# A change to a kernel

A Trainium2 kernel in raw Bass. Each change is traced through the code before it is run; then its result is given, and at the end why.

## The inputs

From the reference program:

~~~python
D_MODEL = 1024
BATCH = 1
SEQ = 512
DEPTH = 2
HEAD_DIM = 64
MIX_WIDTH = D_MODEL
A_HEADS = 4
DIFF_QK_DIM = HEAD_DIM // 2
DIFF_V_DIM = HEAD_DIM
B_HEADS = 6
C_HEADS = 6
DILATED_PATTERNS = ((128, 1), (512, 4), (2048, 16))
Q_BLOCK = 128
ROPE_THETA = 10000.0
D_FF = 2816
CONV_WIDTH = 3
NORM_EPS = 1e-6
SUBLN_EPS = 1e-5
FORGET_BIAS_INIT = 4.0
A_Q = A_HEADS * 2 * DIFF_QK_DIM
A_K = A_HEADS * 2 * DIFF_QK_DIM
A_V = A_HEADS * DIFF_V_DIM
B_W = B_HEADS * HEAD_DIM
C_W = C_HEADS * HEAD_DIM
IN_COLS = A_Q + A_K + A_V + 3 * B_W + 3 * C_W + C_HEADS
DEPTH_2 = 1
CHUNK = 64
N_MEM = 256
D_MIX = D_MODEL
D_RNN = D_MIX // 2
D_ATT = D_MIX - D_RNN
N_RNN_BLOCKS = 8
RNN_BLOCK = D_RNN // N_RNN_BLOCKS
CONV_WIDTH_2 = 4
RG_LRU_C = 8.0
N_ATT_HEADS = 8
ATT_HEAD_DIM = D_ATT // N_ATT_HEADS
LEFT_CHUNKS = 8
BAND = (LEFT_CHUNKS + 1) * CHUNK
REL_CLIP = 128
N_XHEADS = 4
XHEAD_DIM = D_MODEL // N_XHEADS
N_GROUPS = 4
EXPERTS_PER_GROUP = 8
N_EXPERTS = N_GROUPS * EXPERTS_PER_GROUP
def setup_inputs(seed=0):
    out = dict(first_inputs(seed))
    for name, value in second_inputs(seed + 1).items():
        if name != "x":
            out[name + "_2"] = value
    return out
def setup_inputs(seed=0):
    import zlib
    import numpy as np
    out = dict(_drawn_inputs(seed))
    spreads = {}
    factors = {'g_attn': 3.802,
     'subln_g': 3.404,
     'g_mlp': 3.593,
     'conv_b': 3.867,
     'rnn_ba_2': 8.0,
     'rnn_bx_2': 4.858,
     'gn_att_w_2': 3.18,
     'ln2_w_2': 8.0,
     'mem_norm_w_2': 8.0,
     'router_group_b_2': 64.0,
     'router_expert_b_2': 38.352,
     'final_norm_w_2': 7.772,
     'ln3_w_2': 8.0}
    for name, (base, spread) in spreads.items():
        noise = np.random.default_rng([zlib.crc32(name.encode()), seed]).standard_normal(out[name].shape)
        drawn = base * np.exp(spread * noise) if base else spread * noise
        out[name] = jnp.asarray(drawn.astype(out[name].dtype))
    for name, factor in factors.items():
        out[name] = (out[name] * factor).astype(out[name].dtype)
    return out
~~~

## The kernel

This version passes the check below. Parts that the changes do not touch are left out, as marked.

~~~python
import math
from contextlib import ExitStack
import numpy as np
import concourse.bass as bass
from concourse import mybir
P = 128
T = 512
NT = T // P
D = 1024
KD = D // P
DEPTH = 2
HD = 64
# ... lines 13 to 36 left out
BLOCKS = EXPERTS + OVER
PAD_ROW = 4096
TURN = (0, 1, 2, None, 3, 4, None, 5, 6, 7)
TURNS = len(TURN)
SPARE = {q: n for n, q in enumerate(q for q in range(TURNS) if TURN[q] is None)}
COLUMN = [EXPERTS + len(SPARE) * (b // TURNS) + SPARE[b % TURNS] if TURN[b % TURNS] is None else 8 * (b // TURNS) + TURN[b % TURNS] for b in range(BLOCKS)]
# ... lines 43 to 127 left out
def build(nc, a):
    with ExitStack() as ctx:
# ... lines 130 to 136 left out
        hT, arena, S, tmp, kc = [sb(n, shape) for n, shape in shared.items()]
# ... lines 138 to 200 left out
        psum = ctx.enter_context(nc.psum_tensor("bank", [P, 8, 512], F32))
        bank = [psum[:, i, :] for i in range(8)]
# ... lines 203 to 232 left out
        eg, ea, eaT = hT[:, 4, :], hT[:, 5, :], hT[:, 6, :].rearrange("p (k c) -> p k c", k=4)
# ... lines 234 to 242 left out
        names = """consts_in tables_in mod_copied x_in rows_in small_in w6_in mod_in0 mod_in1 mod_in2 mod_in3 mod_in4 mod_in5 mod_in6 mod_in7
# ... lines 244 to 253 left out
            in0_done in1_done silu_e act_e actT_turned actT_ready down0_done down1_done y0_ready y1_ready y_out0 y_out1 y_got0 y_got1 y_got2
# ... lines 255 to 305 left out
        def next_layer(l):
            return nc.s_assert_within(l + 1, 1, DEPTH - 1, skip_runtime_bounds_check_because="the branch is taken for l < DEPTH - 1 only")
# ... lines 308 to 311 left out
        def _(sp):
# ... lines 313 to 441 left out
            def load_turn(g, q, parts):
                g, q = g + q // TURNS, q % TURNS
                if TURN[q] is None:
# ... lines 445 to 447 left out
                    with sp.If(has_rows > 0):
                        for m in parts:
                            for half in range(2):
                                sp.wait_ge(s[f"in{half}_done" if m < 2 else f"down{half}_done"], g * TURNS + q)
                            load_part(e, TURN[q - 1] % 2, m, f"w_o{m}")
                else:
                    e, slot = g * 8 + TURN[q], TURN[q] % 2
                    was = q - 1
                    while TURN[was] is None or TURN[was] % 2 != slot:
                        if TURN[was] is None and TURN[was - 1] % 2 == slot:
                            break
                        was -= 1
                    for m in parts:
                        for half in range(2):
                            sp.wait_ge(s[f"in{half}_done" if m < 2 else f"down{half}_done"], g * TURNS + (was + 1))
# ... lines 463 to 471 left out
            for g in range(BLOCKS // TURNS - 1):
                for q in range(3, TURNS + 3):
                    load_turn(g, q, (0, 1))
                    load_turn(g, q - 1, (2,))
            for q in range(3, TURNS - 1):
                load_turn(BLOCKS // TURNS - 1, q, (0, 1))
                load_turn(BLOCKS // TURNS - 1, q - 1, (2,))
            load_turn(BLOCKS // TURNS - 1, TURNS - 2, (2,))
            load_turn(BLOCKS // TURNS - 1, TURNS - 1, (0, 1, 2))
            for par in range(2):
                sp.wait_ge(s[f"y_out{par}"], 16 * (BLOCKS // 2))
# ... lines 483 to 489 left out
        def _(pe):
# ... lines 491 to 535 left out
            def feature_half(b, w, j, src, width=T, before=None):
                for k in range(KD):
                    if before is not None:
# ... lines 539 to 547 left out
            def proj_half(b, i, j, lo, between=None):
                for k in range(KD):
                    ins = proj_mm(b, i, k, j, lo(k), k == 0, k == KD - 1)
                    if k == KD // 2 - 1 and between is not None:
# ... lines 552 to 560 left out
            def proj_token(b, i, j, lo, between=None):
                for t in range(2):
                    if t and between is not None:
# ... lines 564 to 605 left out
            def attention(jobs, U, N, J, Q, scores, lows=None, copied=None, beside=None):
                n = len(jobs)
                tile0 = tiles_before(jobs)
                for j in range(n + LAG + 1):
# ... lines 610 to 613 left out
                    if beside is not None:
                        beside(j)
                    if LAG <= j < n + LAG:
                        jj = j - LAG
                        if jj == 0 and copied is not None:
# ... lines 619 to 627 left out
                    if j >= LAG + 1:
# ... lines 629 to 631 left out
                        if qb == 0 and g >= 4:
                            pe.wait_ge(s["o_copied"], Q + (g // 2 - 1))
                            if lows is not None and g >= 8:
# ... lines 635 to 880 left out
            def to_x(i0, first, lo, arrived, chunk=None):
                for d in range(KD):
# ... lines 883 to 885 left out
                    if d >= 2:
                        pe.wait_ge(s["x_updated"], first + d - 1)
                        proj_half(bank[d % 2], i, j, lo).then_inc(s["tiles_done"], 1)
                        if chunk is not None:
# ... lines 890 to 894 left out
                if chunk is not None:
# ... lines 896 to 981 left out
            def turn_act(b):
                pe.wait_ge(s["act_e"], b * 2 + 2)
                if b and TURN[(b - 1) % TURNS] is None:
                    pe.wait_ge(s["actT_ready"], b)
                for k in range(4):
                    ins = nc.tensor.transpose(bank[6][:, k * P:(k + 1) * P], ea[:, k:k + D_EXP - 3:4], ident)
                ins.then_inc(s["actT_turned"], 1)
            def expert_weights(slot, m):
                return ering[:, 3 * (1 - slot) + m, :].rearrange("p (k n) -> p k n", k=4 if m == 2 else KD)
            def gate_up(par, slot, half):
                up0, gate0 = (0, SUB) if half == 0 else (SUB, 0)
                for k in range(KD):
                    x = xsT[:, par, k, half * SUB:(half + 1) * SUB]
                    mm(bank[half][gate0:gate0 + SUB, :], x, expert_weights(slot, 0)[:, k, :], start=k == 0, stop=k == KD - 1)
                    ins = mm(bank[half][up0:up0 + SUB, :], x, expert_weights(slot, 1)[:, k, :], start=k == 0, stop=k == KD - 1)
                ins.then_inc(s[f"in{half}_done"], 1)
            def down(par, slot, half):
                for k in range(4):
                    x = eaT[:, k, half * SUB:(half + 1) * SUB]
                    for c in range(2):
                        ins = mm(bank[2 + half][c * SUB:(c + 1) * SUB, :], x, expert_weights(slot, 2)[:, k, c * T:(c + 1) * T], start=k == 0, stop=k == 3)
                ins.then_inc(s[f"down{half}_done"], 1)
            def second_half(flag, work, par, slot, done):
                with pe.If(flag > 0):
                    work(par, slot, 1)
                with pe.Else():
                    pe.sem_inc(s[done], 1)
            def expert_in(g, q, first=False):
                g, q = g + q // TURNS, q % TURNS
                b, par = g * TURNS + q, q % 2
                if TURN[q] is None:
                    o, slot = g * len(SPARE) + SPARE[q], TURN[q - 1] % 2
                    has_rows = pe.value_load(blkU[0:1, bass.ds(o, 1)], min_val=0, max_val=1)
                    i, n = q % XS, g * (TURNS // XS) + q // XS
                    pe.wait_ge(s[f"xe_in{i}"], n * 16 + 16)
                    pe.wait_ge(s["act_e"], b * 2)
                    with pe.If(has_rows > 0):
# ... lines 1019 to 1022 left out
                        gate_up(par, slot, 0)
                        gate_up(par, slot, 1)
# ... lines 1025 to 1028 left out
                else:
                    e, slot = g * 8 + TURN[q], TURN[q] % 2
# ... lines 1031 to 1034 left out
                    for m in range(2):
                        pe.wait_ge(s[f"w_e{3 * slot + m}"], g * 64 + (16 * (TURN[q] // 2) + 16))
                    gate_up(par, slot, 0)
                    second_half(more, gate_up, par, slot, "in1_done")
            def expert_out(g, q, first=False):
                g, q = g + q // TURNS, q % TURNS
                b, par = g * TURNS + q, q % 2
                if TURN[q] is None:
                    o, slot = g * len(SPARE) + SPARE[q], TURN[q - 1] % 2
# ... lines 1044 to 1046 left out
                    with pe.If(has_rows > 0):
                        turn_act(b)
                        pe.wait_ge(s["actT_ready"], b + 1)
                        pe.wait_ge(s["w_o2"], o * 16 + 16)
                        down(par, slot, 0)
                        down(par, slot, 1)
                    with pe.Else():
                        pe.sem_inc(s["actT_turned"], 1)
                        pe.sem_inc(s["down0_done"], 1)
                        pe.sem_inc(s["down1_done"], 1)
                else:
                    e, slot = g * 8 + TURN[q], TURN[q] % 2
                    more = pe.value_load(blkM[0:1, bass.ds(e, 1)], min_val=0, max_val=1)
                    pe.wait_ge(s["actT_ready"], b + 1)
# ... lines 1061 to 1063 left out
                    pe.wait_ge(s[f"w_e{3 * slot + 2}"], g * 64 + (16 * (TURN[q] // 2) + 16))
                    down(par, slot, 0)
                    second_half(more, down, par, slot, "down1_done")
            def expert_turn(g, q, first=False, last=False):
                b = g * TURNS + q
# ... lines 1069 to 1074 left out
                if TURN[(q - 1) % TURNS] is not None:
                    turn_act(b - 1)
                if TURN[q % TURNS] is None:
                    pe.wait_ge(s["xeT_ready"], b + 1)
                if TURN[(q + 1) % TURNS] is not None:
                    turn_rows((q + 1) % XS, g * (TURNS // XS) + (q + 1) // XS)
# ... lines 1081 to 1089 left out
            for g in range(BLOCKS // TURNS - 1):
                for q in range(2, TURNS + 2):
                    expert_turn(g, q)
            for q in range(2, TURNS):
                expert_turn(BLOCKS // TURNS - 1, q, last=q == TURNS - 1)
            turn_act(BLOCKS - 1)
            expert_out(BLOCKS // TURNS - 1, TURNS - 1)
# ... lines 1097 to 1114 left out
        def _(act):
# ... lines 1116 to 1120 left out
            def norm_sum(n, before, b=7, also=None):
                for k in range(KD):
                    if also is not None:
# ... lines 1124 to 1134 left out
            def norm_hi(k, hn0):
                act.wait_ge(s["hn_ready"], hn0 + (k + 1))
                af(hT_r[:, k, :], hn[:, k % 2, :], ACT.Copy).then_inc(s["h_ready"], 1)
            def attention(jobs, U, N, J, out, after=None, tail=None):
# ... lines 1139 to 1141 left out
                for j in range(n + LAG + 1):
                    if j < n:
# ... lines 1144 to 1148 left out
                        if after is not None:
                            after(jobs[j])
                    if LAG <= j < n + LAG:
                        jj = j - LAG
                        w = (jobs[jj][3] + 1) * P
                        for tile in range(tile0[jj], tile0[jj + 1]):
# ... lines 1155 to 1157 left out
                            af(turned(tile)[:, 0:w], bank[4 + tile % 2][:, 0:w], ACT.Copy).then_inc(s["pt_ready"], 1)
                    if j >= LAG + 2 and last_of_pair(jobs[j - LAG - 2]):
                        pair = jobs[j - LAG - 2][2] // 2
                        act.wait_ge(s["pv_done"], J + (j - LAG - 1))
                        af(out(pair), bank[6 + pair % 2][:, :], ACT.Copy).then_inc(s["o_copied"], 1)
                if tail is not None:
# ... lines 1164 to 1166 left out
                af(out(pair), bank[6 + pair % 2][:, :], ACT.Copy).then_inc(s["o_copied"], 1)
            def early(l, n):
                if 2 <= n < EARLY + 2:
# ... lines 1170 to 1174 left out
                    af(turned(job % 2)[:, 0:w], bank[4][:, 0:w], ACT.Copy).then_inc(s["pt_ready"], 1)
# ... lines 1176 to 1181 left out
            def split_hi(l, n):
# ... lines 1183 to 1186 left out
                for piece in range(n_pieces(i)):
                    af(w_hi[i % 2][piece], w_slot(arena, i, piece), ACT.Copy).then_inc(s["hi_ready"], 1)
            def proj_split(l, i):
# ... lines 1190 to 1197 left out
                for piece in range(2):
                    af(proj_hi(i, piece), proj_lo(arena, i, piece), ACT.Copy).then_inc(s["hi_ready"], 1)
            def proj_split2(i):
# ... lines 1201 to 1207 left out
                for piece in range(2):
                    af(proj_hi(i, piece), proj_lo(arena, i, piece), ACT.Copy).then_inc(s["hi_ready"], 1)
            def mod_copy(done, b, dst):
                act.wait_ge(s["mod_used"], done)
                af(dst, b[:, :], ACT.Copy).then_inc(s["mod_copied"], 1)
            def gated_split_hi(l, f):
                act.wait_ge(s["act_ready"], l * FT + (f + 1))
                af(gated_hi[:, f % FH, :], gated_full[:, f % FH, :], ACT.Copy).then_inc(s["gated_hi"], 1)
# ... lines 1216 to 1224 left out
            af(toep[:, 0, :], bank[0][:, :], ACT.Copy).then_inc(s["mod_copied"], 1)
            with act.Fori(0, DEPTH) as l:
# ... lines 1227 to 1231 left out
                af(wfz_r[:, 0, :, :], wfz[:, :, :], ACT.Copy).then_inc(s["fz_hi"], 1)
                proj_split(l, 1)
                for h in range(2 * IN_SLOTS):
# ... lines 1235 to 1241 left out
                    if h in ROPE:
# ... lines 1243 to 1246 left out
                        af(raw[:, r % 2, :], b[:, :], ACT.Copy, scale=scale).then_inc(s["acc_copied"], 1)
                    elif h in QK_OF:
                        af(qk[:, QK_OF[h], :], b[:, :], ACT.Copy, scale=-HD ** -0.5 if h < 17 else 1.0).then_inc(s["acc_copied"], 1)
                    else:
                        c, t = V_OF[h - h % 2] * P, 2 * (h % 2)
                        af(v[:, t:t + 2, c:c + 2 * P], b[:, :].rearrange("p (t c) -> p t c", t=2), ACT.Copy).then_inc(s["acc_copied"], 1)
# ... lines 1253 to 1263 left out
                for pair in range(2):
                    act.wait_ge(s["pv_done"], l * len(JOBS) + EARLY // 2 * (pair + 1))
                    af(hT[:, pair, :], early_bank(pair)[:, :], ACT.Copy).then_inc(s["o_copied"], 1)
# ... lines 1267 to 1271 left out
                for t in range(2):
                    act.wait_ge(s["sub_done"], l * 2 + (t + 1))
                    af(hT_r[:, t, :], sub_dev(t), ACT.Copy).then_inc(s["sub_hi"], 1)
# ... lines 1275 to 1283 left out
                for n in range(MLP_SLOTS):
# ... lines 1285 to 1295 left out
                    af(gpad[:, f % 2, 2:T + 2], bank[4 * hh + 2 * (f % 2) + 1][:, :], ACT.Copy).then_inc(s["gpad_ready"], 1)
# ... lines 1297 to 1312 left out
            for k in range(KD):
                act.wait_ge(s["x_updated"], 48 + k + 1)
                af(hT_r[:, k, :], xT[:, k, :], ACT.Copy, scale=pc2[:, E_LN1 + k:E_LN1 + k + 1]).then_inc(s["h_ready"], 1)
# ... lines 1316 to 1323 left out
            for k in range(KD):
                act.wait_ge(s["mem_turned"], k + 1)
                af(memT[:, k, :], bank[2 + k // 2][:, k % 2 * NMEM:(k % 2 + 1) * NMEM], ACT.Copy, scale=pc2[:, E_MEM + k:E_MEM + k + 1]).then_inc(s["mem_ready"], 1)
# ... lines 1327 to 1331 left out
            for h in range(2 * IN2):
                if h >= 16:
# ... lines 1334 to 1338 left out
                    for t in range(2):
                        ins = af(v[:, t0 + t, c:c + 2 * P], bank[h % 2][:, t * 2 * P:(t + 1) * 2 * P], ACT.Copy, scale=token_rs[:, t0 + t:t0 + t + 1])
# ... lines 1341 to 1347 left out
                if h == 2 * IN2 - 3:
                    for k in range(2):
                        af(mem_hi[:, 2 * k:2 * k + 2, :], mem_full[:, 2 * k:2 * k + 2, :], ACT.Copy).then_inc(s["mem_ready"], 1)
# ... lines 1351 to 1383 left out
            def take_key(h):
                act.wait_ge(s["tiles_done"], tiles(L, 2 * XK_AT + h + 1))
                af(xk[:, h, :], bank[h % 2][:, 0:NMEM], ACT.Copy).then_inc(s["acc_copied"], 1)
            def group_hi(grp):
                for k in range(CT):
                    act.wait_ge(s["g_ready"], CT * grp + k + 1)
                    af(hT_r[:, CT * grp + k, :], S[:, k, :], ACT.Copy).then_inc(s["h_ready"], 1)
# ... lines 1391 to 1403 left out
            take_key(5)
            proj_split2(OUT_AT)
            group_hi(1)
            take_key(6)
            take_key(7)
            proj_split2(OUT_AT + 1)
            def beside_out2(k):
                if k in (0, 3, 6):
                    proj_split2(OUT_AT + 2 + k // 3)
            norm_sum(7, 64, also=beside_out2)
            proj_split2(XV_AT + 1)
            for h in range(8):
                act.wait_ge(s["tiles_done"], tiles(L, 2 * XV_AT + h + 1))
                c = h // 2 * QUARTER
                af(xv[:, h % 2, c:c + QUARTER], bank[h % 2][:, 0:QUARTER], ACT.Copy).then_inc(s["acc_copied"], 1)
                if h % 2:
                    norm_hi(h - 1, 4 * KD)
                    norm_hi(h, 4 * KD)
                    proj_split2(XV_AT + (h + 1) // 2 + 1)
            for h in range(8):
                act.wait_ge(s["tiles_done"], tiles(L, 2 * XQ_AT + h + 1))
                af(xq[:, h, :], bank[h % 2][:, :], ACT.Copy).then_inc(s["acc_copied"], 1)
                if h % 2:
                    proj_split2(XQ_AT + (h + 1) // 2 + 1)
            U, J, G = L * UNITS + UNITS2, L * PTILES + PTILES2, L * len(JOBS) + len(JOBS2)
            n = XHEADS * NT
            for j in range(n + 4):
                if j < n:
                    act.wait_ge(s["max_ready"], U + j + 1)
                    if j >= NS:
                        act.wait_ge(s["t_done"], J + j - NS + 1)
                    af(S[:, j % NS, 0:NMEM], bank[j % NS][:, 0:NMEM], ACT.Exp, scale=XDIM ** -0.5, bias=mx[:, 1, j % 8:j % 8 + 1],
                       accum_out=mx[:, 2, j % 8:j % 8 + 1]).then_inc(s["exp_done"], 1)
                if 2 <= j < n + 2:
                    jj = j - 2
                    g, qb = divmod(jj, NT)
                    act.wait_ge(s["t_done"], J + jj + 1)
                    if qb == 0 and g >= 2:
                        act.wait_ge(s["pv_done"], G + g - 1)
                    af(PTx[:, g % 2, 0:2, qb * P:(qb + 1) * P], bank[4 + jj % 2][:, 0:2 * P].rearrange("p (k q) -> p k q", q=P), ACT.Copy).then_inc(s["pt_ready"], 1)
                if j >= 4 and (j - 4) % NT == NT - 1:
                    g = (j - 4) // NT
                    act.wait_ge(s["pv_done"], G + g + 1)
                    for dt in range(2):
                        af(hT_r[:, 2 * g + dt, :], bank[6 + dt][:, :], ACT.Copy).then_inc(s["o_copied"], 1)
            def x_tok_copy(k):
                act.wait_ge(s["x_tok_turned"], k + 1)
                for pair in range(2):
                    af(xtok_pairs[pair][:, :, k * P:(k + 1) * P], bank[2 + k % 2][:, 2 * pair * P:2 * (pair + 1) * P].rearrange("p (t c) -> p t c", t=2),
                       ACT.Copy).then_inc(s["x_tok_ready"], 1)
            for k in range(KD):
                if k in (0, 3):
                    proj_split2(SLOTS2 - 2 + k // 3)
                if k == 1:
                    af(small[:, 36:37], epsc[:, 0:1], ACT.Sqrt)
                act.wait_ge(s["x_updated"], 72 + k + 1)
                if k >= 2:
                    act.wait_ge(s["sq_used"], 8 * KD + (k - 1))
                af(sq[:, k % 2, :], xT[:, k, :], ACT.Square).then_inc(s["sq_ready"], 1)
                if k >= 1:
                    x_tok_copy(k - 1)
            act.wait_ge(s["logits_done"], 1)
            af(rs[SUB:P, :], bank[7][SUB:P, :], ACT.Copy).then_inc(s["logits_out"], 1)
            act.wait_ge(s["logits_done"], 2)
            af(token_std, bank[6][:, SUB:SUB + 3 * P + 1:P], ACT.Sqrt, bias=epsc[:, 0:1]).then_inc(s["std_ready"], 1)
            x_tok_copy(KD - 1)
            act.wait_ge(s["x_tok_ready"], 2 * KD)
            act.wait_ge(s["rs_ready"], DEPTH + 3)
            for t in range(NT):
                af(x_rows[:, t, :], xtok[t], ACT.Copy, scale=token_scale[:, t:t + 1]).then_inc(s["h_tok_ready"], 1)
                act.wait_ge(s["h_tok_ready"], t + 1)
                act.dma_start(h_dram[t * P:(t + 1) * P, :], x_rows[:, t, :]).then_inc(s["h_tok_out"], 16)
            act.wait_ge(s["group_shifted"], 1)
            af(rg4[:, 0, :, :], rg4[:, 0, :, :], ACT.Exp).then_inc(s["sel_exp"], 1)
            act.wait_ge(s["second_shifted"], 1)
            af(rsm[:, 4, :], rsm[:, 4, :], ACT.Exp).then_inc(s["sel_exp"], 1)
            act.dma_start(fw, bass.AP(a["final_norm_w_2"].tensor, 0, [[0, P], [1, D]])).then_inc(s["fw_in"], 16)
            def expert_silu(b, first=False):
                for half, gate0 in enumerate((SUB, 0)):
                    act.wait_ge(s[f"in{half}_done"], b + 1)
# ... lines 1484 to 1492 stand in the diff
                act.wait_ge(s["down0_done"], b + 1)
                for c in range(2):
                    af(ysb[0:SUB, par, c * T:(c + 1) * T], bank[2][c * SUB:(c + 1) * SUB, :], ACT.Copy).then_inc(s["y0_ready"], 1)
            act.wait_ge(s["h_tok_out"], 16 * NT)
            expert_silu(0, True)
# ... lines 1498 to 1518 stand in the diff
                    act.wait_ge(s[f"down{half}_done"], BLOCKS)
                    af(ysb[half * SUB:(half + 1) * SUB, 1, c * T:(c + 1) * T], bank[2 + half][c * SUB:(c + 1) * SUB, :], ACT.Copy).then_inc(s[f"y{half}_ready"], 1)
            af(small[:, 36:37], epsc[:, 0:1], ACT.Sqrt)
            for t in range(NT):
                if t < 2:
                    act.wait_ge(s["tiles_done"], tiles(DEPTH, 2 * SLOTS2) + 2 * t + 2)
                else:
                    act.wait_ge(s["y_used"], t - 1)
                af(ysb[:, 0, :], last_x[t] if t < 2 else xtok[t], ACT.Square, accum_out=small[:, 32 + t:33 + t]).then_inc(s["fin_sq"], 1)
                act.wait_ge(s["fin_sq"], t + 1)
                af(small[:, 36 + t:37 + t], small[:, 32 + t:33 + t], ACT.Sqrt, scale=1.0 / D, bias=epsc[:, 0:1]).then_inc(s["fin_std"], 1)
        @block.vector
        def _(dve):
            vec = nc.vector
            base = [0, 0]
            def link(ins):
                base[1] += 1
                ins.then_inc(s["chain"], 1)
                dve.wait_ge(s["chain"], base[0] + base[1])
            def stt(out, in0, sc, in1, op0, op1):
                return vec.scalar_tensor_tensor(out=out, in0=in0, scalar=sc, in1=in1, op0=op0, op1=op1)
            def log_sigmoid_terms(z, e, t, out, announce, wait_exp):
                stt(e, z, -1.0, z, ALU.mult, ALU.max).then_inc(announce, 1)
                wait_exp()
                link(vec.tensor_scalar(t, e, 2.0, None, ALU.add))
                link(vec.reciprocal(t, t))
                link(vec.tensor_tensor(e, e, t, ALU.mult))
                link(vec.tensor_tensor(t, e, e, ALU.mult))
                link(vec.tensor_scalar(out, t, ATANH[0], None, ALU.mult))
            def log_sigmoid_sum(z, e, t, out):
                for c in ATANH[1:]:
                    link(stt(out, out, c, t, ALU.add, ALU.mult))
                link(stt(out, out, 1.0, e, ALU.add, ALU.mult))
                link(vec.tensor_scalar(t, z, 0.0, None, ALU.min))
                link(stt(out, out, -2.0, t, ALU.mult, ALU.add))
            def log_sigmoid(z, e, t, out, announce, wait_exp):
                log_sigmoid_terms(z, e, t, out, announce, wait_exp)
                log_sigmoid_sum(z, e, t, out)
            vec.memset(epsc[:, 0:1], NORM_EPS)
            vec.memset(cz[:, :, :], 0.0)
            vec.memset(epsc[:, 1:2], SUBLN_EPS)
            vec.memset(epsc[:, 2:3], NORM_EPS * EPS2)
            vec.memset(one6[:, :], 1.0)
            vec.memset(gpad[:, :, :], 0.0)
            vec.memset(F2[:, :].bitcast(F32), 0.0)
            vec.memset(pcall[:, :, :], 0.0)
            link(vec.memset(wgate[:, :, :, :], 0.0))
            vec.memset(small[:, :], 0.0).then_inc(s["setup_ready"], 1)
            dve.wait_ge(s["setup_ready"], 1)
            dve.wait_ge(s["rows_turned"], 4)
            link(vec.tensor_copy(small[:, 8:16], bank[0][:, 96:104]))
            vec.memset(small[:, 60:61], 0.0).then_inc(s["cols_copied"], 1)
            for l in range(DEPTH):
                vec.tensor_copy(pcall[:, l, 0:NPRM], bank[1 + l][:, 0:NPRM])
                vec.tensor_copy(pcall[:, l, C_MOD:NCOL], bank[0][:, l * 48:(l + 1) * 48])
            link(vec.tensor_copy(pc2[:, 0:NPRM2], bank[3][:, 0:NPRM2]))
            link(vec.tensor_tensor(pc2[:, E_ROOT:E_ROOT + KD], pc2[:, E_FIN:E_FIN + KD], pc2[:, E_FIN:E_FIN + KD], ALU.mult))
            vec.tensor_scalar(pc2[:, E_ROOT:E_ROOT + KD], pc2[:, E_ROOT:E_ROOT + KD], EPS2, None, ALU.add).then_inc(s["fin_gain"], 1)
            link(vec.tensor_tensor(pc2[:, E_LN1:E_LN1 + KD], pc2[:, E_LN1:E_LN1 + KD], pc2[:, E_FIN:E_FIN + KD], ALU.mult))
            for k in range(KD):
                dve.wait_ge(s["x_turned"], k + 1)
                vec.tensor_copy(xT[:, k, :], bank[4 + k % 2][:, :]).then_inc(s["x_updated"], 1)
            dve.wait_ge(s["small_in"], 32)
            for l in range(DEPTH):
                link(vec.tensor_copy(pcall[0:C_HEADS, l, 106:107], fb[:, l:l + 1]))
            for l in range(DEPTH):
                for m in range(2):
                    link(vec.tensor_tensor(lamp[:, l, 2 * m, :], lamp[:, l, 2 * m, :], lamp[:, l, 2 * m + 1, :], ALU.mult))
                    link(vec.tensor_reduce(small[:, 16 + 2 * l + m:17 + 2 * l + m], lamp[:, l, 2 * m, :], AX.X, ALU.add))
            vec.memset(small[:, 60:61], 0.0).then_inc(s["cols_copied"], 1)
            dve.wait_ge(s["lam_exp"], 1)
            for l in range(DEPTH):
                lam_init = 0.8 - 0.6 * math.exp(-0.3 * l)
                link(vec.tensor_tensor(small[:, 28:29], small[:, 21 + 2 * l:22 + 2 * l], small[:, 20 + 2 * l:21 + 2 * l], ALU.subtract))
                link(vec.tensor_scalar(pcall[:, l, C_LAM:C_LAM + 1], small[:, 28:29], -lam_init, None, ALU.add))
                link(vec.tensor_scalar(pcall[:, l, C_SUB:C_SUB + 1], pcall[:, l, C_SUB:C_SUB + 1], 1.0 - lam_init, None, ALU.mult))
            log_sigmoid(pc2[:, E_LAM:E_LAM + CT], small[:, 40:44], small[:, 44:48], small[:, 48:52], s["lam2"],
                        lambda: dve.wait_ge(s["lam2"], 2))
            vec.tensor_scalar(pc2[:, NPRM2:NPRM2 + CT], small[:, 48:52], 8.0, None, ALU.mult)
            vec.tensor_scalar(pc2[:, NPRM2 + CT:NPRM2 + 2 * CT], small[:, 48:52], -8.0, None, ALU.mult)
# ... lines 1599 to 1611 left out
            def norm(n, g, table, shift, stds=None, out=hT, done="h_ready", halfway=False):
                if not halfway:
                    norm_recip(n if stds is None else stds)
                for k in range(KD):
                    if shift is not None:
# ... lines 1617 to 1624 left out
                if shift is not None:
# ... lines 1626 to 1629 left out
            def norm_split(done, g, also=None):
                for k in range(KD):
# ... lines 1632 to 1637 left out
                    if also is not None:
# ... lines 1639 to 1659 left out
            def add_to_x(d, b, gate):
                if gate is None:
# ... lines 1662 to 1665 left out
            def attention(jobs, U, N, mask_of, before=None, after=None):
                n = len(jobs)
                tile0 = tiles_before(jobs)
                for j in range(n + 1):
                    if j < n:
                        w = (jobs[j][3] + 1) * P
                        if before is not None:
# ... lines 1673 to 1691 left out
                    if after is not None:
# ... lines 1693 to 1992 left out
            def to_x(i, beside=None):
                for d in range(KD):
# ... lines 1995 to 1998 left out
                    if beside is not None:
# ... lines 2000 to 2056 left out
                link(vec.tensor_reduce(rsm[:, 9, :], key, AX.X, ALU.max))
                link(tt(onehot, key, b(rsm[:, 9, :]), ALU.is_equal))
            glog = rlog[:, :, 0:GROUPS]
            first_max(glog, GROUPS, rsm[:, 0, :], rg4[:, 1, :, :], rg4[:, 2, :, :])
            tt(rg4[:, 0, :, :], glog, rsm[:, 0, :].unsqueeze(2).to_broadcast([P, NT, GROUPS]), ALU.subtract).then_inc(s["group_shifted"], 1)
            link(vec.tensor_scalar(rg4[:, 2, :, :], rg4[:, 2, :, :], 1.0, -NEG, ALU.subtract, ALU.mult))
            el = rt[:, 0, :, :]
            for t in range(NT):
                ins = tt(el[:, t, :].rearrange("p (g e) -> p g e", g=GROUPS), rlog[:, t, GROUPS:NR].rearrange("p (g e) -> p g e", g=GROUPS),
                         rg4[:, 2, t, :].unsqueeze(2).to_broadcast([P, GROUPS, PER_GROUP]), ALU.add)
            link(ins)
            first_max(el, EXPERTS, rsm[:, 1, :], rt[:, 1, :, :], rt[:, 2, :, :])
            link(stt(el, rt[:, 2, :, :], 3.0 * NEG, el, ALU.mult, ALU.add))
            first_max(el, EXPERTS, rsm[:, 2, :], rt[:, 1, :, :], rt[:, 3, :, :])
            tt(rt[:, 5, :, :], rt[:, 2, :, :], rt[:, 3, :, :], ALU.add).then_inc(s["sel_ready"], 1)
            tt(rsm[:, 4, :], rsm[:, 2, :], rsm[:, 1, :], ALU.subtract).then_inc(s["second_shifted"], 1)
            vec.memset(zero_rows, 0.0)
            for j in range(2):
                vec.tensor_scalar(token[:, j, :], kc[:, K_TOK:K_TOK + NT], float(j * T - PAD_ROW), None, ALU.add)
            dve.wait_ge(s["count_done"], 1)
            link(vec.tensor_reduce(e32[:, 5, :], bank[5][:, 0:NT * EXPERTS].rearrange("p (t e) -> p e t", t=NT), AX.X, ALU.add))
            link(vec.tensor_scalar(e32[:, 0, :], e32[:, 5, :], -1.0, float(BLK - 1), ALU.add, ALU.max))
            link(vec.tensor_copy(i32[:, 0, :], e32[:, 0, :]))
            shift = int(math.log2(BLK))
            link(vec.tensor_scalar(i32[:, 1, :], i32[:, 0, :], shift, shift, ALU.arith_shift_right, ALU.logical_shift_left))
            link(vec.tensor_copy(e32[:, 1, :], i32[:, 1, :]))
            link(vec.tensor_tensor_scan(e32[:, 2, :], one6[:, 0:EXPERTS], e32[:, 1, :], 0.0, ALU.mult, ALU.add))
            base_of = kc[:, K_BASE:K_BASE + EXPERTS]
            link(stt(e32[:, 3, :], e32[:, 2, :], float(BLK * (EXPERTS - 1)), e32[:, 1, :], ALU.add, ALU.subtract))
            link(tt(e32[:, 3, :], e32[:, 3, :], base_of, ALU.subtract))
            each = lambda x: x.unsqueeze(1).to_broadcast([P, NT, EXPERTS])
            rank, pos = bank[4][:, 0:NT * EXPERTS].rearrange("p (t e) -> p t e", t=NT), rt[:, 4, :, :]
            link(vec.tensor_scalar(rt[:, 1, :, :], rank, float(BLK), None, ALU.is_ge))
            link(tt(rt[:, 1, :, :], rt[:, 1, :, :], each(e32[:, 3, :]), ALU.mult))
            link(tt(pos, rank, each(base_of), ALU.add))
            link(tt(pos, pos, rt[:, 1, :, :], ALU.add))
            for j in range(2):
                link(tt(rt[:, 1, :, :], rt[:, 2 + j, :, :], pos, ALU.mult))
                link(vec.tensor_reduce(rsm[:, 10 + j, :], rt[:, 1, :, :], AX.X, ALU.add))
            slot = rsm[:, 10:12, :]
            link(vec.tensor_copy(slot_i[:, 0, :, :], slot))
            link(vec.tensor_scalar(slot_i[:, 1, :, :], slot_i[:, 0, :, :], shift, shift, ALU.arith_shift_right, ALU.logical_shift_left))
            link(vec.tensor_copy(slot_f[:, 0, :, :], slot_i[:, 1, :, :]))
            link(tt(slot_f[:, 1, :, :], slot, slot_f[:, 0, :, :], ALU.subtract))
            dve.wait_ge(s["slots_in"], 16)
            for j in range(2):
                wide = [P, NT, BLOCKS]
                link(tt(block_is[:, j, :, :], block_ids.unsqueeze(1).to_broadcast(wide), slot_f[:, 0, j, :].unsqueeze(2).to_broadcast(wide), ALU.is_equal))
                link(tt(block_is[:, j, :, :], block_is[:, j, :, :], token[:, j, :].unsqueeze(2).to_broadcast(wide), ALU.mult))
                wide = [P, NT, P]
                tt(row_is[:, j, :, :], row_ids.unsqueeze(1).to_broadcast(wide), slot_f[:, 1, j, :].unsqueeze(2).to_broadcast(wide), ALU.is_equal).then_inc(s["rows_found"], 1)
            dve.wait_ge(s["src_made"], 1)
            made = bank[6][:, 0:BLOCKS]
            link(vec.tensor_scalar(std[:, 64:64 + BLOCKS], made, float(T - PAD_ROW), float(T), ALU.is_ge, ALU.mult))
            link(stt(rs[:, 64:64 + BLOCKS], made, float(PAD_ROW), std[:, 64:64 + BLOCKS], ALU.add, ALU.subtract))
            vec.tensor_copy(src_c[:, :], rs[:, 64:64 + BLOCKS]).then_inc(s["plan_ready"], 1)
            link(vec.tensor_scalar(e32[:, 4, :], e32[:, 5, :], float(SUB), None, ALU.is_gt))
            vec.tensor_copy(blkM[:, :], e32[:, 4, :])
            cmp = toep[:, 0, 0:OVER * EXPERTS].rearrange("p (b e) -> p b e", b=OVER)
            link(tt(cmp, e32[:, 2, :].unsqueeze(1).to_broadcast([P, OVER, EXPERTS]), kc[:, K_BB:K_BB + OVER].unsqueeze(2).to_broadcast([P, OVER, EXPERTS]), ALU.is_le))
            link(vec.tensor_reduce(std[:, 0:OVER], cmp, AX.X, ALU.add))
            link(vec.tensor_scalar(rs[:, 0:OVER], std[:, 0:OVER], float(EXPERTS), None, ALU.is_lt))
            vec.tensor_copy(blkU[:, :], rs[:, 0:OVER])
            link(vec.tensor_scalar(std[:, 0:OVER], std[:, 0:OVER], float(EXPERTS - 1), None, ALU.min))
            vec.tensor_copy(blkE[:, :], std[:, 0:OVER])
            link(vec.tensor_scalar(std[:, 128:128 + BLOCKS], made, float(PAD_ROW), None, ALU.add))
            vec.tensor_copy(src_y[:, :], std[:, 128:128 + BLOCKS]).then_inc(s["plan_ready"], 1)
            def expert_rows(b, par, first=False, b0=4):
                dve.wait_ge(s["xe_turned"], b + 1)
                if not first:
                    for half in range(2):
                        dve.wait_ge(s[f"in{half}_done"], b - 1)
                for k in (0, 4):
                    gain = gcol[:, k:k + 4].unsqueeze(2).to_broadcast([P, 4, P])
                    ins = tt(xsT[:, par, k:k + 4, :], bank[b0 + k // 4][:, :].rearrange("p (k c) -> p k c", k=4), gain, ALU.mult)
                ins.then_inc(s["xeT_ready"], 1)
            def expert_act(b, first=False):
                if not first:
                    dve.wait_ge(s["actT_turned"], b)
                for half in range(2):
# ... lines 2137 to 2142 stand in the diff
                dve.wait_ge(s["down1_done"], b + 1)
                for c in range(2):
                    vec.tensor_copy(ysb[SUB:P, par, c * T:(c + 1) * T], bank[3][c * SUB:(c + 1) * SUB, :]).then_inc(s["y1_ready"], 1)
            expert_rows(0, 0, True)
            expert_rows(1, 1, True, 2)
            dve.wait_ge(s["sel_exp"], 1)
            link(vec.tensor_reduce(rsm[:, 5, :], rg4[:, 0, :, :], AX.X, ALU.add))
            dve.wait_ge(s["sel_exp"], 2)
            link(vec.tensor_scalar(rsm[:, 6, :], rsm[:, 4, :], 1.0, None, ALU.add))
            link(tt(rsm[:, 6, :], rsm[:, 6, :], rsm[:, 5, :], ALU.mult))
            link(vec.reciprocal(rsm[:, 7, :], rsm[:, 6, :]))
            link(tt(rsm[:, 8, :], rsm[:, 7, :], rsm[:, 4, :], ALU.mult))
            link(vec.tensor_scalar(slot_f[:, 0, :, :], slot, -float(BLK * COLUMN[BLOCKS - 1]), None, ALU.add))
            for j, part in enumerate((last_is, last_part)):
                for t in range(NT):
                    ins = vec.tensor_scalar(part[:, t, :], row_ids, slot_f[:, 0, j, t:t + 1], rsm[:, 7 + j, t:t + 1], ALU.is_equal, ALU.mult)
# ... lines 2159 to 2178 stand in the diff
                link(stt(xtok[t], y_got_t[:, 2 * t, :], rsm[:, 7, t:t + 1], xtok[t], ALU.mult, ALU.add))
                ins = stt(xtok[t], y_got_t[:, 2 * t + 1, :], rsm[:, 8, t:t + 1], xtok[t], ALU.mult, ALU.add)
                if t < 2:
                    ins.then_inc(s["y_added"], 1)
                else:
                    link(ins)
            def last_add(t):
                for c in range(2):
                    dve.wait_ge(s["tiles_done"], tiles(DEPTH, 2 * SLOTS2) + 2 * t + c + 1)
                    ins = tt(xtok[t][:, c * T:(c + 1) * T], xtok[t][:, c * T:(c + 1) * T], bank[last_bank[c][t]][:, :], ALU.add)
                ins.then_inc(s["y_used"], 1)
            def scaled(t):
                dve.wait_ge(s["fin_std"], t + 1)
                link(vec.reciprocal(small[:, 36 + t:37 + t], small[:, 36 + t:37 + t]))
                stt(xtok[t], last_x[t] if t < 2 else xtok[t], small[:, 36 + t:37 + t], fw, ALU.mult, ALU.mult).then_inc(s["out_ready"], 1)
            scaled(0)
            last_add(2)
            scaled(1)
            last_add(3)
            scaled(2)
            scaled(3)
        @block.gpsimd
        def _(pool):
            pool.wait_ge(s["plan_ready"], 1)
            pool.wait_ge(s["h_tok_out"], 16 * NT)
            pool.wait_ge(s["x_tok_turned"], KD)
            def take_rows(b):
                if b >= XS:
                    pool.wait_ge(s["xe_turned"], b - XS + 1)
                pool.indirect_dma_start(xs[b % XS], None, h_dram, bass.IndirectOffsetOnAxis(src_c[:, COLUMN[b]:COLUMN[b] + 1], 0),
                                        bounds_check=T - 1, oob_is_err=False).then_inc(s[f"xe_in{b % XS}"], 16)
            def give_rows(b):
                for half in range(2):
                    pool.wait_ge(s[f"y{half}_ready"], 2 * b + 2)
                pool.indirect_dma_start(ys_dram, bass.IndirectOffsetOnAxis(src_y[:, COLUMN[b]:COLUMN[b] + 1], 0), ysb[:, b % 2, :], None,
                                        bounds_check=2 * T - 1, oob_is_err=False).then_inc(s[f"y_out{b % 2}"], 16)
            for b in range(XS):
                take_rows(b)
            pool.wait_ge(s["plan_ready"], 2)
            pool.indirect_dma_start(ys_dram, bass.IndirectOffsetOnAxis(src_y[:, COLUMN[BLOCKS - 1]:COLUMN[BLOCKS - 1] + 1], 0), zero_rows, None,
                                    bounds_check=2 * T - 1, oob_is_err=False).then_inc(s["y_out1"], 16)
            for b in range(BLOCKS - 1):
                if b + XS < BLOCKS:
                    take_rows(b + XS)
                give_rows(b)
def constants():
    k = np.zeros((P, NK), np.float32)
    p, pos = np.arange(P), np.arange(T, dtype=np.float32)
    for at_c, at_s, at_r, dim in ((K_CA, K_SA, K_RA, HD // 2), (K_CB, K_SB, K_RB, HD)):
        inv = (1.0 / (np.float32(10000.0) ** (np.arange(0, dim, 2, dtype=np.float32) / np.float32(dim)))).astype(np.float32)
        ang = inv[(p % dim) % (dim // 2)][:, None] * pos[None, :]
        k[:, at_c:at_c + T] = np.cos(ang.astype(np.float64))
        low = p % dim < dim // 2
        k[:, at_s:at_s + T] = np.sin(ang.astype(np.float64))
        if dim == HD:
            k[:, at_s:at_s + T] *= np.where(low, 1.0, -1.0)[:, None]
        else:
            for m in range(P):
                k[m + dim // 2 if low[m] else m - dim // 2, at_r + m] = -1.0 if low[m] else 1.0
    dist = p[:, None] - np.arange(T)[None, :] + (T - P)
    k[:, K_MA:K_MA + T] = np.where(dist >= 0, 0.0, -NEG)
    c = (dist <= 128).astype(int) + (dist % 4 == 0) + (dist % 16 == 0)
    k[:, K_MB:K_MB + T] = np.where((dist >= 0) & (c > 0), -np.log(np.maximum(c, 1)), -NEG)
    k[:, K_ID:K_ID + P] = np.eye(P)
    k[:, K_ON:K_ON + P] = 1.0
    k[:, K_OD:K_OD + P] = 1.0 / D
    k[:, K_OR:K_OR + P] = 1.0 / D_RNN
    k[:, K_BO:K_BO + P] = (p[:, None] // HD == p[None, :] // HD) / float(HD)
    k[:, K_TRI:K_TRI + P] = p[:, None] < p[None, :]
    for h in range(C_HEADS):
        k[[h, SEL_LO + h, SEL_TWO + h, SEL_TWO + SEL_LO + h], K_SEL + h * P:K_SEL + (h + 1) * P] = 1.0
    k[:, K_TOK:K_TOK + NT] = p[:, None] + P * np.arange(NT)[None, :]
    k[:, K_EI:K_EI + EXPERTS] = EXPERTS - np.arange(EXPERTS)[None, :]
    k[:, K_BB:K_BB + OVER] = BLK * np.arange(OVER)[None, :]
    k[:, K_BASE:K_BASE + EXPERTS] = BLK * np.arange(EXPERTS)[None, :]
    return k
def kernel(**inputs):
    import concourse.bacc as bacc
    from concourse.bass_utils import run_bass_kernel_spmd
    arr = {n: np.ascontiguousarray(x) for n, x in inputs.items()}
# ... lines 2259 to 2287 left out
~~~

## The check

Each version is built for the chip and then run in the instruction-level simulator with its race detector on. The run must end, and the outputs must be finite and agree with the reference within bounds. A version can fail by a data race, a semaphore race, a deadlock, NaN or inf, wrong values, a read of memory that it has not written, or a refusal by the build. The simulator fills memory that was never written with NaN and refuses most reads of bytes that still belong to an earlier tile.

## Change 1, to the kernel above

~~~diff
--- before.py
+++ after.py
@@ -1484,9 +1484,6 @@
                     if not first:
                         act.wait_ge(s["act_e"], b * 2)
                     af(eg[half * SUB:(half + 1) * SUB, :], bank[half][gate0:gate0 + SUB, :], ACT.Silu).then_inc(s["silu_e"], 1)
-            def copy_act(b):
-                act.wait_ge(s["actT_turned"], b + 1)
-                af(eaT, bank[6][:, :].rearrange("p (k c) -> p k c", k=4), ACT.Copy).then_inc(s["actT_ready"], 1)
             def copy_out(b, par, sent):
                 if sent is not None:
                     act.wait_ge(s[f"y_out{par}"], sent)
@@ -1498,21 +1495,16 @@
             act.wait_ge(s["src_made"], 2)
             af(last_of, bank[7][:, :], ACT.Copy).then_inc(s["plan_ready"], 1)
             expert_silu(1)
-            copy_act(0)
             copy_out(0, 0, None)
             expert_silu(2)
-            copy_act(1)
             copy_out(1, 1, None)
             for g in range(1, BLOCKS // 2 - 1):
                 for par in range(2):
                     expert_silu(g * 2 + (1 + par))
-                    copy_act(g * 2 + par)
                     copy_out(g * 2 + par, par, g * 16 + 16 * par)
             n = BLOCKS // 2 - 1
-            copy_act(BLOCKS - 2)
             copy_out(BLOCKS - 2, 0, n * 16)
             expert_silu(BLOCKS - 1)
-            copy_act(BLOCKS - 1)
             act.wait_ge(s["y_out1"], n * 16 + 16)
             for c in range(2):
                 for half in range(2):
@@ -2137,6 +2129,12 @@
                     at = slice(half * SUB, (half + 1) * SUB)
                     dve.wait_ge(s["silu_e"], b * 2 + (half + 1))
                     tt(ea[at, :], eg[at, :], bank[half][at, :], ALU.mult).then_inc(s["act_e"], 1)
+            def copy_act(b):
+                dve.wait_ge(s["actT_turned"], b + 1)
+                if b:
+                    for half in range(2):
+                        dve.wait_ge(s[f"down{half}_done"], b)
+                vec.tensor_copy(eaT, bank[6][:, :].rearrange("p (k c) -> p k c", k=4)).then_inc(s["actT_ready"], 1)
             def expert_copy(b, par, sent):
                 if sent is not None:
                     dve.wait_ge(s[f"y_out{par}"], sent)
@@ -2159,20 +2157,22 @@
             link(ins)
             tt(last_is, last_is, last_part, ALU.add).then_inc(s["rows_found"], 1)
             expert_act(0, True)
-            expert_act(1)
-            expert_rows(2, 0)
-            expert_copy(0, 0, None)
-            expert_act(2)
-            expert_rows(3, 1)
-            expert_copy(1, 1, None)
-            for g in range(1, BLOCKS // 2 - 1):
-                for par in range(2):
-                    expert_act(g * 2 + (1 + par))
-                    expert_rows(g * 2 + (2 + par), par)
-                    expert_copy(g * 2 + par, par, g * 16 + 16 * par)
-            n = BLOCKS // 2 - 1
-            expert_copy(BLOCKS - 2, 0, n * 16)
+            def out_copied(b):
+                expert_copy(b, b % 2, (b // 2) * 16 if b >= 2 else None)
+            def spare_next(b):
+                return TURN[(b + 2) % TURNS] is None
+            for b in range(BLOCKS - 2):
+                copy_act(b)
+                if b and spare_next(b - 1):
+                    out_copied(b - 1)
+                expert_act(b + 1)
+                expert_rows(b + 2, b % 2)
+                if not spare_next(b):
+                    out_copied(b)
+            copy_act(BLOCKS - 2)
+            out_copied(BLOCKS - 2)
             expert_act(BLOCKS - 1)
+            copy_act(BLOCKS - 1)
             dve.wait_ge(s["fw_in"], 16)
             for t in range(NT):
                 dve.wait_ge(s[f"y_got{t}"], 16)
~~~

### Trace

1. The diff, in order.
 - ScalarE hunk 1: removes `copy_act(b)` (wait `actT_turned`, bank 6 to `eaT`, increment `actT_ready`).
 - ScalarE hunk 2: removes all `copy_act` calls. `copy_out` keeps its arguments, `g * 16 + 16 * par`.
 - VectorE hunk 1: adds `copy_act(b)` with waits on `actT_turned` and, for b > 0, on `down0_done` and `down1_done`.
 - VectorE hunk 2: replaces the expert loop. `out_copied(b)` calls `expert_copy` with `(b // 2) * 16 if b >= 2 else None`. The copy for b-1 is deferred where `spare_next(b - 1)`. The engine touches, among others, `ea`, `eaT`, banks 0, 1, 3, 4, 5, 6, `xsT`, `ysb`, and the semaphores `act_e`, `xeT_ready`, `y1_ready`, `y_out0`, `y_out1`.

2. Is `vec.tensor_copy(eaT, bank[6]...)` legal? The source is PSUM, the destination is `hT[:, 6, :]` in SBUF, and both are 512 elements per partition. The Trainium skill's PSUM page lets VectorE read PSUM. The operand is legal.

3. Can `eaT` be overwritten while `down` reads it? `copy_act(1)` waits `down0_done >= 1` and `down1_done >= 1`, which are the increments of block 0. A middle block such as b=17 waits for 17 on both, so blocks 0 to 16 are done. The last, b=39, waits for 39. These waits replace the ordering lost with ScalarE's queue, where `copy_out(b-1)` preceded the copy. For a spare turn without rows, `pe.sem_inc` supplies counts; the lines just before that branch (1044 to 1046) are left out, and the earlier `expert_copy` already relied on the same counts of `down1_done`. No failure is shown here.

4. Can bank 6 be rewritten before VectorE has read it? `expert_out` for an ordinary block waits `actT_ready >= b + 1`, and the next `turn_act` follows on the tensor queue. After a spare, `turn_act(b)` has `pe.wait_ge(s["actT_ready"], b)`. `actT_ready` is now incremented only by VectorE, once per block. The value seen by PE is unchanged: 1 after block 0, 40 after block 39.

5. Does the new VectorE order form a cycle? Trip b=0: `copy_act(0)` needs `turn_act(0)`, which needs `act_e >= 2`, given by `expert_act(0, True)`. Then come `expert_act(1)`, `expert_rows(2)` and `out_copied(0)`.
 Trip b=1: `TURN[3]` is None, so `spare_next(1)` is true and `out_copied(1)` is deferred.
 Trip b=2: `copy_act(2)` needs `turn_act(2)` (`act_e >= 6`, given in trip 1) and the down matmuls of block 1, which need `actT_ready >= 2`, given in trip 1. Then `out_copied(1)` runs, then `expert_act(3)`, `expert_rows(4)`, `out_copied(2)`.
 Trip b=3, a spare: `turn_act(3)` inside `expert_out` needs `act_e >= 8`, given in trip 2. The printed dependences run forward. Lines 1069 to 1074 and 1081 to 1089 are left out, so the complete PE order is not established.

6. Is any block omitted or doubled by the deferral? Within a group the deferred blocks are q=1 and q=4, as TURN[3] and TURN[6] are None; each is emitted in the next trip through `spare_next(b - 1)`. The lists above give eight ordinary turns and two spare ones; 32 experts fit four groups, so `BLOCKS` is 40 with `BLOCKS` divisible by 10. The loop ends at b=37, where `TURN[39 % 10]` is 7, so block 37 is not deferred. Block 38 follows explicitly, and block 39's output stays with ScalarE, in the tail of its function. The coverage is complete.

7. Does `out_copied` wait long enough before reusing `ysb`? The old VectorE call was `expert_copy(g * 2 + par, par, g * 16 + 16 * par)`. The new value is `(b // 2) * 16`, that is `g * 16` for both parities. For even blocks these agree: block 2 waits `y_out0 >= 16`, the send of block 0. For odd blocks the extra 16 has gone: block 3 now waits `y_out1 >= 16`, formerly 32.

8. Is the extra 16 needed? Pool issues, before any `give_rows`, an indirect DMA from `zero_rows` that ends `.then_inc(s["y_out1"], 16)`. Then `give_rows(1)` sends `ysb[:, 1, :]` and adds 16 more. So `y_out1` reaches 16 by the zero send alone and 32 only once both are complete. Block 3 may therefore pass its wait with block 1's send still reading `ysb[:, 1, :]`. A middle case, block 21: the count needed is 16 + 10 * 16 = 176, and the new wait asks for 160. The last odd case in the loop, block 37, needs 304 and asks for 288. SP's final `16 * (BLOCKS // 2)` = 320 agrees with one zero send plus nineteen odd blocks 1 to 37, which confirms the count.

9. Does something else order that send before VectorE's write to `ysb[SUB:P, 1, ...]`? VectorE then waits `down1_done >= 4`. ScalarE's `copy_out(3)` still waits `y_out1 >= 32`, but it writes only partitions 0 to SUB-1, and its `y0_ready` for block 3 comes after that wait, whereas VectorE does not wait for `y0_ready`. PE's down of block 3 can at most have waited on the copies of block 2, whose ScalarE wait is `y_out0 >= 16`, about block 0. Pool's `give_rows(1)` only starts the DMA; later Pool instructions do not mean it has finished. The printed lines hold no edge from the completion of block 1's send to VectorE's write of block 3.

10. What kind of failure is met? VectorE's write of `ysb` and the Pool DMA's read of the same bytes are unordered. The wait of 16 also meets two sends on one semaphore; the Trainium skill's DMA page warns that two DMAs in flight sharing a semaphore can fill a wait with each other's partial increments. That may be a semaphore hazard too, at the same spot, since the zero send and block 1's send have no wait between them on Pool. Wrong values would depend on timing.

11. Weighing: the `eaT` and bank 6 handoffs close, and the loop shows no cycle in the printed lines. The lost 16 on `y_out1` is missing on every schedule, from block 3 on. The forecast is a data race on the odd half of `ysb` between the row-scatter DMA and VectorE's next output copy, with a semaphore race as the nearest alternative name.

Verdict before the run: it fails with a data race (chance of passing: 5 in 100).

### Result

The version failed with a data race.

~~~text
RaceCondition: Single-core race (core 0)
WRITE(hT) without proper synchronization with prior op READ(hT) that updates y_out1 to 32, but this WRITE only waited on y_out1 >= 16. The prior op is SDMA packets on SWDGE queue 0 (qPoolDynamic) engines 0,1,2,3,4,5,6,7,8,9,10,11,12,13,14,15 (#9 on engine 0).
Prior Instruction I-19276 :  PL DMACopy out=[dt.float32@y_scratch_set:[[1024, 1024], [1, 1024]]] in=[dt.float32@hT_set+1024:[[4096, 128], [1, 1024]], dt.int32@src_y_set+1:[[40, 128], [1, 1]], R[Pool_val_1023_19274]] queue=qPoolDynamic mode=Copy oob_is_err=False cce_op=AluOpType.bypass single_packet=False ant_dge_precooked=False  update:S[y_out1]+=16
Current Instruction I-18561 : DVE TensorCopy wait:S[down1_done]>=4 out=[dt.float32@hT_set+263168:[[4096, 64], [1, 512]]] in=[dt.float32@bank_set+1536:[[4096, 64], [1, 512]]]  update:S[y1_ready]++1
~~~

## Trying a fix

Steps 7 to 9 found it: I-19276 is block 1's send, taking y_out1 to 32; I-18561 is block 3's VectorE copy, behind only 16. The `(b // 2) * 16` in `out_copied` must supply another 16 for odd blocks; no other printed wait has this slip.

~~~diff
--- before.py
+++ after.py
@@ -2159,5 +2159,5 @@
             expert_act(0, True)
             def out_copied(b):
-                expert_copy(b, b % 2, (b // 2) * 16 if b >= 2 else None)
+                expert_copy(b, b % 2, (b // 2 + b % 2) * 16 if b >= 2 else None)
             def spare_next(b):
                 return TURN[(b + 2) % TURNS] is None
~~~

Block 3 now waits for 32, block 37 for 304, and even blocks keep their counts, so each `ysb` half is free before VectorE rewrites it. The longer wait needs only the send of block b-2, whose copies come earlier, so no cycle appears in the printed lines. The remaining risk is a later fault in the moved `copy_act` or the deferred copies, against PE waits in left-out lines. Chance of passing: 86 in 100.

The patched version passed the check.

The run confirms that the 16 restored for odd blocks removes the race and that no later fault shows in the simulator; the patched version was not run on a chip. The patch cures the fault and keeps the whole change, giving up only the early start of odd copies that made the race. "The longer wait needs only the send of block b-2" is false: an odd block's count also includes the zero send and every earlier odd send.

## Why change 1 failed

The rule that decides the case is the Trainium skill's DMA page: only the full increment shows that a DMA has finished. That full count comes from the code, zero send included. Before the change the term `16 * par` in VectorE's own call protected these lines, and ScalarE's `copy_out` still has it. The result on a chip could be harmed: an early write would put block 3's values in block 1's rows. No chip run shows it.

The trace in hindsight. Steps 7 and 8 decided it, and step 9's finding of no other edge agrees with the message. Step 5 rested partly on the left-out start of `expert_turn`, step 9 on left-out waits before `down`. The pass settles, for the simulator, the doubts on the moved `copy_act`, on bank 6 and `eaT`, and on the deferred copies, since all stand unchanged in the patched version. One clause of step 10 is false as written: Pool does wait between the zero send and block 1's send, on `y0_ready` and `y1_ready` in `give_rows(0)` and `give_rows(1)`. None of the printed waits there is for the zero send's completion, so the two sends can still be in flight together. With the repair, block 3 waits for the total of both sends issued on `y_out1` by then, so no partial count can meet it.

To carry over. When a loop over block parity is rewritten with one formula for a DMA wait count, recount for each parity every increment that its semaphore receives, including a send issued once before the loop.
